# A change to a kernel

A Trainium2 kernel in raw Bass. Each change is traced through the code before it is run; then its result is given, and at the end why.

## The inputs

From the reference program:

~~~python
D_MODEL = 1024
BATCH = 1
SEQ = 256
DEPTH = 2
N_A = DEPTH // 2
N_B = DEPTH - N_A
CONV_W = 3
HEAD_DIM = 64
N_HEADS = D_MODEL // HEAD_DIM
N_KV_HEADS = 4
GROUP = N_HEADS // N_KV_HEADS
WINDOW = 128
BLOCK = 128
ROT_DIM = HEAD_DIM // 4
ROPE_THETA = 500000.0
D_FF = ((8 * D_MODEL // 3 + 255) // 256) * 256
EPS = 1e-6
NEG = -1e30
DEPTH_2 = 1
MLA_HEADS = 8
Q_LORA_RANK = 256
KV_LORA_RANK = 128
QK_NOPE_DIM = 64
QK_ROPE_DIM = 32
V_HEAD_DIM = 64
MLA_SCALE = (QK_NOPE_DIM + QK_ROPE_DIM) ** -0.5
Q_BLOCK = 128
RET_HEADS = 8
RET_HEAD_DIM = 64
RET_CHUNK = 128
D_MIX = MLA_HEADS * V_HEAD_DIM + RET_HEADS * RET_HEAD_DIM
D_FF_2 = 2816
ROPE_THETA_2 = 10000.0
IN_SIZES = (Q_LORA_RANK, KV_LORA_RANK, QK_ROPE_DIM,
            RET_HEADS * RET_HEAD_DIM, RET_HEADS * RET_HEAD_DIM,
            RET_HEADS * RET_HEAD_DIM, RET_HEADS * RET_HEAD_DIM)
D_IN = sum(IN_SIZES)
SPLIT_POINTS = tuple(int(s) for s in np.cumsum(IN_SIZES)[:-1])
_drawn_inputs = setup_inputs
def setup_inputs(seed=0):
    out = dict(first_inputs(seed))
    for name, value in second_inputs(seed + 1).items():
        if name != "x":
            out[name + "_2"] = value
    return out
def setup_inputs(seed=0):
    import zlib
    import numpy as np
    out = dict(_drawn_inputs(seed))
    spreads = {}
    factors = {'b_sinks': 4.022,
     'ffn1_norm_2': 8.0,
     'mix_norm_2': 7.213,
     'q_norm_2': 8.0,
     'kv_norm_2': 8.0,
     'ffn2_norm_2': 23.341}
    for name, (base, spread) in spreads.items():
        noise = np.random.default_rng([zlib.crc32(name.encode()), seed]).standard_normal(out[name].shape)
        drawn = base * np.exp(spread * noise) if base else spread * noise
        out[name] = __import__('jax').numpy.asarray(drawn.astype(out[name].dtype))
    for name, factor in factors.items():
        out[name] = (out[name] * factor).astype(out[name].dtype)
    return out
~~~

## The kernel

This version passes the check below. Parts that the changes do not touch are left out, as marked.

~~~python
import math
from contextlib import ExitStack
import numpy as np
import concourse.bass as bass
from concourse import mybir
F32 = mybir.dt.float32
F32R = mybir.dt.float32r
BF16 = mybir.dt.bfloat16
I32 = mybir.dt.int32
ALU = mybir.AluOpType
ACT = mybir.ActivationFunctionType
AX = mybir.AxisListType
P = 128
D = 1024
KT = D // P
# ... lines 16 to 30 left out
class Phase:
    def __init__(self, mixer, index, first_chunk, first_block):
        self.mixer, self.index = mixer, index
        self.nb, self.cols, self.kd = (8, 384, 1) if mixer else (11, 512, 2)
# ... lines 35 to 54 left out
B_INDEX, C_INDEX, LAST = 2, 5, 7
# ... lines 56 to 83 left out
def walk_prep(step, t, phase):
    step("turn", t, phase)
    step("parts", t, phase)
# ... lines 87 to 89 left out
def walk_block_step(ph, s, shift, step, freed):
# ... lines 91 to 110 left out
    if s == 1:
        step("parts", 1, ph.index)
# ... lines 113 to 140 left out
def walk_last_follower(ph, step, freed):
    b = ph.nb - 1
    g = ph.g_chunk(b)
    early = 0 if ph.mixer else 2
    step("R", g, early, 0)
    step("G", 1, b, 0)
    step("turn", 0, ph.index + 1)
    step("D", 1, b - 1, 0)
    step("parts", 0, ph.index + 1)
    freed += [*range(g + early, g + ph.cg), *range(ph.d_chunk(b - 1), ph.d_chunk(b - 1) + ph.kd)]
    step("T", 1, b, 0)
    if ph.mixer:
        step("Y", 1, b, 0)
    refill(step, freed, 2 if ph.mixer else 3)
def last_product(ph, step, freed):
    step("D", 1, ph.nb - 1, 0)
    step("tail", 1, ph.index)
    freed += range(ph.d_chunk(ph.nb - 1), ph.d_chunk(ph.nb - 1) + ph.kd)
def walk_mixer(ph, step, freed):
# ... lines 160 to 162 left out
    step("tail", 0, ph.index)
    step("join", 0, ph.index)
    walk_last_follower(ph, step, freed)
def walk_ffn_step(ph, s, shift, step, freed, open_end=None):
    step("G", 0, s, shift)
    if s == 0:
        if open_end:
# ... lines 170 to 172 left out
            step("join", 1, ph.index - 1)
            refill(step, freed, 2)
        else:
            walk_prep(step, 1, ph.index)
# ... lines 177 to 179 left out
    if s == 1 and open_end:
        walk_prep(step, 1, ph.index)
# ... lines 182 to 200 left out
def walk_ffn(eng, ph, step, trips, freed, open_end=None):
# ... lines 202 to 204 left out
    with eng.Fori(0, trips) as turn:
# ... lines 206 to 210 left out
    if ph is FFN4:
# ... lines 212 to 216 left out
        step("finish",)
        return
    step("D", 0, last, 0)
    step("tail", 0, ph.index)
    step("join", 0, ph.index)
    step("T", 1, last - 1, 0)
    walk_last_follower(ph, step, freed)
def walk_attention(step, freed, open_end):
# ... lines 225 to 237 left out
    step("second", 0)
    projects(0, 0, range(1, 4))
    step("join", 1, FFN1.index)
    project(1, 0, 0)
    walk_prep(step, 1, B_INDEX)
    refill(step, freed)
    projects(1, 0, range(1, 4))
    step("second", 1)
    step("rope", 0, 0)
# ... lines 247 to 254 left out
    step("S", 0)
    refill(step, freed, 1)
    step("E", 0)
    step("rope", 1, 0)
# ... lines 259 to 263 left out
    step("rope", 0, 1)
# ... lines 265 to 267 left out
    step("S", 1)
# ... lines 269 to 277 left out
    step("S", 2)
# ... lines 279 to 285 left out
    step("rope", 1, 1)
    step("PT", 2, 0)
    step("PT", 2, 1)
    step("S", 3)
# ... lines 290 to 301 left out
    step("S", 4)
# ... lines 303 to 305 left out
    for kt in range(3, 6):
# ... lines 307 to 311 left out
    step("S", 5)
    step("E", 5)
    step("PV", 4)
    for kt in range(6, 8):
# ... lines 316 to 321 left out
    step("tail", 0, B_INDEX)
# ... lines 323 to 327 left out
    step("join", 0, B_INDEX)
    output(1, 4)
    refill(step, freed, 1)
    walk_prep(step, 0, B_INDEX + 1)
    for kt in range(5, 7):
        output(1, kt)
    refill(step, freed, 4)
def walk_latent(step, freed, open_end):
# ... lines 336 to 350 left out
    step("join", 1, FFN3.index)
    refill(step, freed, 1)
    projects(0, 0, range(1, 4))
    walk_prep(step, 1, C_INDEX)
    refill(step, freed)
    projects(1, 0)
    step("LAT", 0)
# ... lines 358 to 364 left out
    step("LAT", 1)
# ... lines 366 to 387 left out
    for v in range(1, 8):
# ... lines 389 to 394 left out
        if v in (2, 6):
            step("VC", v // 4)
        if v == 4:
            step("RROPE", 1, 1)
        if v in (2, 4, 6):
            step("decay", v // 2 - 1)
# ... lines 401 to 410 left out
    for hd in range(3, 6):
        step("decay", hd)
# ... lines 413 to 417 left out
    step("decay", 6)
# ... lines 419 to 421 left out
    step("decay", 7)
# ... lines 423 to 439 left out
    step("GNvar", 0)
# ... lines 441 to 446 left out
    step("GNvar", 1)
# ... lines 448 to 460 left out
    for kt in range(4, 8):
        output(0, kt)
    step("tail", 0, C_INDEX)
    step("join", 0, C_INDEX)
    for kt in range(4, 6):
        output(1, kt)
    refill(step, freed, 1)
    walk_prep(step, 0, C_INDEX + 1)
    for kt in range(6, 8):
        output(1, kt)
    step("tail", 1, C_INDEX)
    step("join", 1, C_INDEX)
    refill(step, freed, 2)
def walk(eng, step):
# ... lines 475 to 478 left out
    step("parts", 0, 0)
# ... lines 480 to 493 left out
    def end_of_attention():
        step("O", 1, KT - 1)
        freed.append(B_WO + KT - 1)
        step("tail", 1, B_INDEX)
    walk_ffn(eng, FFN1, lambda *a: step(*a, ph=FFN1), 4, freed, lambda: end_of(MIX))
    walk_attention(lambda *a: step(*a, ph=None), freed, lambda: end_of(FFN1))
    walk_ffn(eng, FFN2, lambda *a: step(*a, ph=FFN2), 4, freed, end_of_attention)
    walk_ffn(eng, FFN3, lambda *a: step(*a, ph=FFN3), 4, freed, lambda: end_of(FFN2))
    walk_latent(lambda *a: step(*a, ph=None), freed, lambda: end_of(FFN3))
    walk_ffn(eng, FFN4, lambda *a: step(*a, ph=FFN4), 3, freed)
def two_pi_parts():
    parts, rest = [], 2 * math.pi
    for _ in range(5):
        unit = 2.0 ** (math.floor(math.log2(rest)) - 6)
        parts.append(math.floor(rest / unit) * unit)
        rest -= parts[-1]
    return parts
def build(nc, x_in, stream, consts_in, table_in, pos_in, posts_in, out):
    with ExitStack() as ctx:
        def sem(name):
            return ctx.enter_context(nc.semaphore(name))
        def rows2(name):
            return [sem(f"{name}{t}") for t in range(2)]
# ... lines 517 to 528 left out
        xTh = [place(f"xTh{t}", [P, KT, P], F32R) for t in range(2)]
        xTl = [place(f"xTl{t}", [P, KT, P], F32R) for t in range(2)]
# ... lines 531 to 552 left out
        hg = [place(f"hg{t}", [P, D], F32) for t in range(2)]
# ... lines 554 to 566 left out
        x2h = [place(f"x2h{t}", [P, KT, P], F32R) for t in range(2)]
        x2l = [place(f"x2l{t}", [P, KT, P], F32R) for t in range(2)]
# ... lines 569 to 624 left out
        cos2 = cosT.rearrange("p (t f) -> p t f", t=2)
        sin2 = sinT.rearrange("p (t f) -> p t f", t=2)
        lg_r2, lg_ax, lg_e, lg_s, lg_z, lg_p, lg = (decay_t[:, i, :] for i in range(7))
        pD = [ctx.enter_context(nc.psum_tensor(f"pD{t}", [P, D], F32)) for t in range(2)]
        pG = [ctx.enter_context(nc.psum_tensor(f"pG{t}", [P, 512], F32)) for t in range(2)]
        pT = [ctx.enter_context(nc.psum_tensor(f"pT{t}", [P, 512], F32)) for t in range(2)]
        w_loaded = [sem(f"w_loaded{i}") for i in range(RAW)]
        early_loaded = [sem(f"early_loaded{i}") for i in range(EARLY)]
        w_high_done = sem("w_high_done")
        w_split = sem("w_split")
        w_freed = sem("w_freed")
        first_loaded = [sem(f"first_loaded{i}") for i in range(FIRST)]
        first_done1, warm_ready = sem("first_done1"), sem("warm_ready")
        x0_loaded, x1_loaded = sem("x0_loaded"), sem("x1_loaded")
        ident_loaded, tables_loaded = sem("ident_loaded"), sem("tables_loaded")
        post_loaded = sem("post_loaded")
        out_by_act, out_by_dve, out_stored = sem("out_by_act"), sem("out_by_dve"), sem("out_stored")
# ... lines 642 to 648 stand in the diff
        cuT_ready, conv_done, ah_ready, aT_ready = (rows2(n) for n in ("cuT_ready", "conv_done", "ah_ready", "aT_ready"))
        halo_zero = sem("halo_zero")
        aB_ready, aF_moved = rows2("aB_ready"), rows2("aF_moved")
        q_done0 = sem("q_done0")
        qkv_ready, rope_done, qkT_psum = rows2("qkv_ready"), sem("rope_done"), rows2("qkT_psum")
        kqT_act, kqT_dve = rows2("kqT_act"), rows2("kqT_dve")
        s_done, sm_ready, p_ready, pn_ready = sem("s_done"), sem("sm_ready"), sem("p_ready"), sem("pn_ready")
        sink_set = sem("sink_set")
        pT_psum, pT_ready, pv_done = sem("pT_psum"), sem("pT_ready"), sem("pv_done")
        aoh_ready, aoT_ready = (rows2(n) for n in ("aoh_ready", "aoT_ready"))
        x_done0, u_done0 = sem("x_done0"), sem("u_done0")
        x_out, lat_ss, lr_ready = rows2("x_out"), sem("lat_ss"), sem("lr_ready")
        latT_psum, latf_ready, lath_ready, latT_ready = (sem(n) for n in ("latT_psum", "latf_ready", "lath_ready", "latT_ready"))
        u_out, mqk_ready, mT_psum = rows2("u_out"), rows2("mqk_ready"), sem("mT_psum")
        mqT_ready, mkT_ready = rows2("mqT_ready"), rows2("mkT_ready")
        ms_psum, mmax_ready, mp_ready = sem("ms_psum"), sem("mmax_ready"), sem("mp_ready")
        mpT_psum, mpT_ready, mpv_done = sem("mpT_psum"), sem("mpT_ready"), sem("mpv_done")
        mn_ready, vm_ready, vc_ready = sem("mn_ready"), sem("vm_ready"), sem("vc_ready")
        rrope_done = rows2("rrope_done")
        rT_psum, rqT_ready, rkT_ready = sem("rT_psum"), sem("rqT_ready"), sem("rkT_ready")
        dm_exp, dm_ready = sem("dm_exp"), sem("dm_ready")
        rs_psum, sd_ready, rpv_done = sem("rs_psum"), sem("sd_ready"), sem("rpv_done")
        rgate, silu_ready = sem("rgate"), sem("silu_ready")
        gn_var, gn_r, gs_ready = sem("gn_var"), sem("gn_r"), sem("gs_ready")
        sq_ready, var_psum, ros_ready, yo_ready = sem("sq_ready"), sem("var_psum"), sem("ros_ready"), sem("yo_ready")
        catT_psum, cath_ready, catT_ready = (rows2(n) for n in ("catT_psum", "cath_ready", "catT_ready"))
        trig_ready, sincos_ready = sem("trig_ready"), sem("sincos_ready")
        pool_chain, ve_chain = sem("pool_chain"), sem("ve_chain")
        ax_ready, e_ready, lg_ready = sem("ax_ready"), sem("e_ready"), sem("lg_ready")
        def slot(c):
            return c % RING * CHUNK
        def raw_of(c):
            if RAW <= c < RAW + EARLY:
                return early[:, (c - RAW) * CHUNK:(c - RAW + 1) * CHUNK]
# ... lines 683 to 690 stand in the diff
            return b == (ph.nb - 1 if t else 0)
        def network(ph):
            return (FFN1, FFN2, FFN3, FFN4).index(ph)
        def turned_act(ph, t, b):
            if turned_by_pe(ph, t, b):
                return pT[t][:, 0:256].rearrange("p (k a r) -> p k a r", k=2, a=4)
            return aF[t][:].rearrange("p (a k r) -> p k a r", a=4, k=2)
        def moved_block(ph, t, b, shift):
            return network(ph) * (ph.nb - 1) + b + t + shift * (RING // (ph.cg + ph.kd))
        def branch_done(eng, t, k, half):
            if half == 0:
                eng.wait_ge(d_half[t], k + 1)
            elif t == 0:
                eng.wait_ge(d_done0, k + 1)
            else:
                eng.wait_ge(w_freed, [FFN1.first_chunk, B_FIRST, FFN2.first_chunk, FFN3.first_chunk,
                                      C_FIRST, FFN4.first_chunk, N_CHUNKS][k])
# ... lines 708 to 715 left out
        def proj_done(eng, j, t):
            if t == 0:
                eng.wait_ge(q_done0, j + 1)
            else:
                eng.wait_ge(w_freed, B_FIRST + 4 * (j + 1))
        def x_product(eng, i, t):
            if t == 0:
                eng.wait_ge(x_done0, i + 1)
            else:
                eng.wait_ge(w_freed, C_X[i] + 4)
        block = ctx.enter_context(nc.Block())
        @block.sync
        def _(sp):
# ... lines 729 to 758 left out
            def finish(ph):
                for ready, count, t, half in ((out_by_act, 1, 0, 0), (out_by_act, 2, 0, 1), (out_by_dve, 1, 1, 1)):
                    sp.wait_ge(ready, count)
                    sp.dma_start(out_half(t, half), hg[t][:, 512 * half:512 * half + 512]).then_inc(out_stored, 16)
                sp.wait_ge(out_stored, 64)
            steps = dict(start=start, fill=fill, R=refill, V=V, finish=finish)
            walk(sp, lambda name, *a, ph=None: steps[name](*a, ph) if name in steps else None)
        @block.gpsimd
        def _(pool):
# ... lines 768 to 783 left out
            def tables():
# ... lines 785 to 789 left out
                for unit in (4096.0, 1.0):
                    link(pool.tensor_scalar(kang, ang, 1.0 / (unit * 2 * math.pi), magic, ALU.mult, ALU.add))
                    link(pool.tensor_scalar(kang, kang, magic, None, ALU.subtract))
# ... lines 793 to 798 left out
                link(pool.tensor_scalar(cang, cang, 3.1415925, -3.1415925, ALU.min, ALU.max))
                pool.tensor_scalar(ang, ang, 3.1415925, -3.1415925, ALU.min, ALU.max).then_inc(trig_ready, 1)
                dec = table[:, T_DECAY:T_DECAY + 16]
                link(pool.tensor_scalar(lg_r2, dec, -1.0, 0.0, ALU.mult, ALU.max))
                link(pool.tensor_scalar(lg_ax, dec, 0.0, None, ALU.max))
                pool.tensor_tensor(lg_ax, lg_ax, lg_r2, ALU.add).then_inc(ax_ready, 1)
            def log_decays():
                pool.wait_ge(e_ready, 1)
                link(pool.tensor_scalar(lg_s, lg_e, 2.0, None, ALU.add))
                link(pool.tensor_tensor(lg_s, lg_s, one_neg, ALU.pow))
                link(pool.tensor_tensor(lg_s, lg_s, lg_e, ALU.mult))
                link(pool.tensor_tensor(lg_z, lg_s, lg_s, ALU.mult))
                link(pool.tensor_scalar(lg_p, lg_z, 1.0 / 17, 1.0 / 15, ALU.mult, ALU.add))
                for n in (13, 11, 9, 7, 5, 3, 1):
                    link(pool.tensor_tensor(lg_p, lg_p, lg_z, ALU.mult))
                    link(pool.tensor_scalar(lg_p, lg_p, 1.0 / n, None, ALU.add))
                link(pool.tensor_tensor(lg_p, lg_p, lg_s, ALU.mult))
# ... lines 816 to 825 stand in the diff
                if t == 1 and p == B_INDEX + 1:
                    log_decays()
            def tail(t, k, ph):
                if k < POST_NORMS:
                    pool.wait_ge(pss_ready[t], 2 * (k + 1))
                    link(pool.tensor_scalar(pms[t], pss[t][:, 0:1], pss[t][:, 1:2], EPS, ALU.add, ALU.add))
                    pool.tensor_tensor(prr[t], pms[t], half_neg[:, 0:1], ALU.pow).then_inc(pr_ready[t], 1)
                    if t == 1:
                        pool.wait_ge(h_ready[0], 2 * (k + 1))
                        pool.wait_ge(h_ready[1], 2 * (k + 1))
                        pool.dma_start(post[:], posts_in[k + 1].partition_broadcast(P)).then_inc(post_loaded, 16)
            def rope(t, part, ph):
                if t == 0 and part == 0:
                    return
                pool.wait_ge(qkv_ready[t], 2 + part)
                n = 8 if part else 12
                qk = qkv[t][:, (1024 if part else 256):(1536 if part else 1024)].rearrange("p (a f) -> p a f", f=HD)
# ... lines 843 to 850 left out
                pool.tensor_tensor(a, tmp[0], tmp[1], ALU.subtract).then_inc(rope_done, 1)
                pool.tensor_tensor(b, tmp[2], tmp[3], ALU.add).then_inc(rope_done, 1)
            def S(n, ph):
# ... lines 854 to 861 left out
            def LAT(t, ph):
# ... lines 863 to 866 left out
            def VC(t, ph):
                pool.wait_ge(vm_ready, t + 1)
                z = rv[t][:].rearrange("p (a f) -> p a f", f=HD)
                pool.tensor_tensor(z, z, gn[t][:, 0, :].unsqueeze(2).broadcast_to([P, RET_HEADS, HD]), ALU.subtract).then_inc(vc_ready, 1)
            def decay(hd, ph):
                pool.wait_ge(dm_exp, 3 * (hd + 1))
                pool.tensor_tensor(dm[hd][:, P:2 * P], dm[hd][:, P:2 * P], dtmp[hd % 2][:], ALU.mult).then_inc(dm_ready, 1)
            def GNvar(part, ph):
                g = gn[part]
                pool.wait_ge(gn_var, part + 1)
                pool.tensor_tensor(g[:, 3, :], g[:, 2, :], half_neg, ALU.pow).then_inc(gn_r, 1)
            def finish(ph):
                def weighted(t, cols):
                    return pool.tensor_tensor(hg[t][:, cols], h[t][:, cols], post[:, cols], ALU.mult)
                pool.wait_ge(post_loaded, 16 * (POST_NORMS + 1))
                pool.wait_ge(end_m, 1)
                pool.tensor_tensor(rr[0], ms[0], half_neg[:, 0:1], ALU.pow).then_inc(end_r, 1)
                pool.wait_ge(h_ready[1], 2 * FFN4.index + 1)
# ... lines 885 to 891 stand in the diff
                    steps[name](*args, ph)
            walk(NoLoop(), lambda name, *a, ph=None: None if name in in_loop else step(name, *a, ph=ph))
        @block.scalar
        def _(sc):
            def split_high(c, static, shift):
                if RAW <= static < RAW + EARLY:
                    sc.wait_ge(early_loaded[static - RAW], 16)
                else:
                    loads = static // RAW + 1 - (EARLY // RAW if static >= RAW else 0)
                    sc.wait_ge(w_loaded[static % RAW], 16 * loads + shift * (16 * RING // RAW))
                if static >= RING:
                    sc.wait_ge(w_freed, c - RING + 1)
                sc.activation(w_high[:, slot(static):slot(static) + CHUNK], raw_of(static), ACT.Copy).then_inc(w_high_done, 1)
            def refill(first, n, shift, ph):
                for c in range(first + RING, first + RING + n):
                    if c < N_CHUNKS:
                        split_high(c + shift * RING, c, shift)
# ... lines 909 to 914 left out
                for c in range(first, first + n):
                    split_high(c, c, 0)
            def square(t, p, half):
                if p == 0:
                    sc.wait_ge(x1_loaded if t else x0_loaded, 16)
                else:
                    sc.wait_ge(h_ready[t], 2 * (p - 1) + half + 1)
                cols = slice(512 * half, 512 * half + 512)
                sc.activation(junk[t][:, cols], h[t][:, cols], ACT.Square, scale=D ** -0.5,
                              accum_out=ss[t][:, half:half + 1]).then_inc(ss_ready[t], 1)
            def high_parts(t, high, n):
                for half in range(2):
                    sc.wait_ge(hg_ready[t], n + half + 1)
                    sc.activation(high[t][:, 4 * half:4 * half + 4, :].rearrange("p k r -> p (k r)"),
                                  hg[t][:, 512 * half:512 * half + 512], ACT.Copy).then_inc(xh_ready[t], 1)
            def turn(t, p, ph):
                square(t, p, 0)
# ... lines 932 to 942 stand in the diff
                left, right, third, fourth = slice(0, 512), slice(512, 1024), slice(512, 768), slice(768, 1024)
                square(0, LAST, 0)
                square(0, LAST, 1)
                square(1, LAST, 0)
                sc.wait_ge(h_ready[1], 2 * (LAST - 1) + 2)
                sc.activation(junk[1][:, third], h[1][:, third], ACT.Square, scale=D ** -0.5,
                              accum_out=ss[1][:, 1:2]).then_inc(ss_ready[1], 1)
                sc.wait_ge(h_ready[1], 2 * (LAST - 1) + 3)
                sc.activation(junk[1][:, fourth], h[1][:, fourth], ACT.Square, scale=D ** -0.5,
                              accum_out=ss_end).then_inc(ss_ready[1], 1)
                sc.wait_ge(end_r, 1)
                scaled(0, left).then_inc(out_by_act, 1)
                scaled(0, right).then_inc(out_by_act, 1)
                sc.wait_ge(end_w, 1)
                sc.wait_ge(end_r, 2)
                scaled(1, left).then_inc(out_by_act, 1)
                sc.wait_ge(out_by_act, 3)
                sc.dma_start(out_half(1, 0), hg[1][:, left]).then_inc(out_stored, 16)
            def tail(t, k, ph):
# ... lines 962 to 967 left out
            def G(t, b, shift, ph):
# ... lines 969 to 971 left out
                elif ph.mixer and b == 0:
# ... lines 973 to 975 left out
                if b == 0:
                    sc.wait_ge(r_ready[t], ph.index + 1)
                sc.activation(gate[t][:], pG[t][:, 0:256], ACT.Copy if ph.mixer else ACT.Silu,
                              scale=rr[t]).then_inc(gate_ready[t], 1)
            def T(t, b, shift, ph):
                if ph.mixer:
# ... lines 982 to 1008 left out
            def proj(j, t, c, ph):
                if c == 3:
                    proj_done(sc, j, t)
                    if j == 0:
                        sc.wait_ge(r_ready[t], B_INDEX + 1)
# ... lines 1014 to 1040 left out
            def AT(t, a, ph):
                sc.wait_ge(pv_done, 3 * a + (3 if t else 1))
                sc.activation(xTh[t][:, 4 * a:4 * a + 4, :].rearrange("p k r -> p (k r)"),
                              pv_bank(t, a), ACT.Copy).then_inc(aoh_ready[t], 1)
            def X(i, t, c, ph):
                if c == 3 and i < 4:
                    x_product(sc, i, t)
                    if i == 0:
                        sc.wait_ge(r_ready[t], C_INDEX + 1)
                    dst = [lat[t][:], rqk[t][:, 0:512], rqk[t][:, 512:1024], rv[t][:]][i]
                    sc.activation(dst, pD[t][:, 0:LATENT if i == 0 else 512], ACT.Copy, scale=rr[t]).then_inc(x_out[t], 1)
            def LAT(t, ph):
# ... lines 1053 to 1098 left out
            def decay(hd, ph):
# ... lines 1100 to 1118 left out
            def MAT(t, ph):
                x_product(sc, 4, t)
                sc.wait_ge(mpv_done, 4 * (t + 1))
                sc.activation(xTh[t][:, 0:4, :].rearrange("p k r -> p (k r)"), pD[t][:, 512:1024], ACT.Copy).then_inc(cath_ready[t], 1)
# ... lines 1123 to 1128 left out
            def RY(t, ph):
                sc.wait_ge(yo_ready, t + 1)
                sc.activation(xTh[t][:, 4:8, :].rearrange("p k r -> p (k r)"), yo[t][:], ACT.Copy).then_inc(cath_ready[t], 1)
            steps = dict(start=start, exp_table=exp_table, fill=fill, R=refill, turn=turn, parts=parts, second=second, finish=finish,
                         tail=tail, G=G, T=T, Y=Y, proj=proj, QKT=QKT, E=E, PT=PT, AT=AT, X=X, LAT=LAT, U=U, MT=MT, ME=ME, MPT=MPT, RT=RT, decay=decay, gate=gate_r, silu=silu, MAT=MAT, SQ=SQ, RY=RY)
            walk(sc, lambda name, *a, ph=None: steps[name](*a, ph) if name in steps else None)
        @block.vector
        def _(ve):
# ... lines 1137 to 1142 left out
            def split_low(c, static):
                ve.wait_ge(w_high_done, c + 1)
                ve.tensor_tensor(w_low[:, slot(static):slot(static) + CHUNK], raw_of(static),
                                 w_high[:, slot(static):slot(static) + CHUNK].bitcast(F32), ALU.subtract).then_inc(w_split, 1)
            def refill(first, n, shift, ph):
                for c in range(first + RING, first + RING + n):
                    if c < N_CHUNKS:
                        split_low(c + shift * RING, c)
            def start(ph):
                ve.memset(warm[:], 0.0).then_inc(warm_ready, 1)
                ve.wait_ge(ident_loaded, 16)
            def sinks():
                ve.wait_ge(tables_loaded, 48)
                chain(ve.tensor_scalar(nsink[:], table[:, T_SINK:T_SINK + 16], -1.0, None, ALU.mult))
            def fill(first, n, ph):
                for c in range(first, first + n):
                    split_low(c, c)
            def gained(t, col, n):
                for half in range(2):
                    ve.wait_ge(hT_psum[t], n + half + 1)
                    g = feats[:, col + 4 * half:col + 4 * half + 4].unsqueeze(2).broadcast_to([P, 4, P])
# ... lines 1164 to 1186 stand in the diff
                def added(t, cols, branch):
                    return ve.scalar_tensor_tensor(h[t][:, cols], branch, 0.5, h[t][:, cols],
                                                   ALU.mult, ALU.add).then_inc(h_ready[t], 1)
                def weighted(t, cols):
                    return ve.tensor_tensor(hg[t][:, cols], h[t][:, cols], post[:, cols], ALU.mult)
                ve.wait_ge(post_loaded, 16 * (POST_NORMS + 1))
                for half, cols in enumerate((left, right)):
                    branch_done(ve, 0, k, half)
                    added(0, cols, pD[0][:, cols])
                    ve.wait_ge(h_ready[0], 2 * k + half + 1)
                    chain(weighted(0, cols))
                joined()
                branch_done(ve, 1, k, 0)
                added(1, left, pD[1][:, left])
                ve.wait_ge(ss_ready[0], 2 * (LAST + 1))
                ve.tensor_scalar(ms[0], ss[0][:, 0:1], ss[0][:, 1:2], EPS, ALU.add, ALU.add).then_inc(end_m, 1)
                ve.wait_ge(d_quarter, 1)
# ... lines 1204 to 1213 left out
                ve.scalar_tensor_tensor(hg[1][:, right], h[1][:, right], rr[1], post[:, right],
                                        ALU.mult, ALU.mult).then_inc(out_by_dve, 1)
            def tail(t, k, ph):
                if k < POST_NORMS:
                    ve.wait_ge(post_loaded, 16 * (k + 1))
                    for half in range(2):
                        cols = slice(512 * half, 512 * half + 512)
                        ve.wait_ge(pss_ready[t], 2 * k + half + 1)
                        chain(ve.tensor_tensor(hg[t][:, cols], pD[t][:, cols], post[:, cols], ALU.mult))
            def join(t, k, ph):
# ... lines 1224 to 1226 left out
                for half in range(2):
# ... lines 1228 to 1230 left out
                    branch, factor = (hg, prr[t]) if k < POST_NORMS else (pD, 1.0 if k == C_INDEX else 0.5)
                    ve.scalar_tensor_tensor(h[t][:, cols], branch[t][:, cols], factor, h[t][:, cols],
                                            ALU.mult, ALU.add).then_inc(h_ready[t], 1)
            def G(t, b, shift, ph):
                n = ph.first_block + b + 1 + shift * (RING // (ph.cg + ph.kd))
                ve.wait_ge(gate_ready[t], n)
                if ph.mixer:
# ... lines 1238 to 1248 left out
            def T(t, b, shift, ph):
                n = ph.first_block + b + 1 + shift * (RING // (ph.cg + ph.kd))
                if ph.mixer:
# ... lines 1252 to 1261 left out
                else:
                    ve.wait_ge(ah_ready[t], n)
                    ve.tensor_tensor(aTl[t][:].rearrange("p k (a r) -> p k a r", a=4), turned_act(ph, t, b),
                                     aTh[t][:].rearrange("p k (a r) -> p k a r", a=4).bitcast(F32), ALU.subtract).then_inc(aT_ready[t], 1)
            def Y(t, b, shift, ph):
                ve.wait_ge(ah_ready[t], ph.first_block + b + 1)
                ve.tensor_tensor(aTl[t][:, 0, :], yT[t][:], aTh[t][:, 0, :].bitcast(F32), ALU.subtract).then_inc(aT_ready[t], 1)
            def rope(t, part, ph):
# ... lines 1270 to 1278 left out
                ve.tensor_tensor(a, rtmp[0][:], rtmp[1][:], ALU.subtract).then_inc(rope_done, 1)
# ... lines 1280 to 1284 left out
            def S(n, ph):
# ... lines 1286 to 1306 left out
            def AT(t, a, ph):
                ve.wait_ge(aoh_ready[t], a + 1)
                ve.tensor_tensor(xTl[t][:, 4 * a:4 * a + 4, :].rearrange("p k r -> p (k r)"), pv_bank(t, a),
                                 xTh[t][:, 4 * a:4 * a + 4, :].rearrange("p k r -> p (k r)").bitcast(F32),
                                 ALU.subtract).then_inc(aoT_ready[t], 1)
            def LAT(t, ph):
# ... lines 1313 to 1316 left out
                ve.tensor_tensor(latTl[:], latf[:], latTh[:].bitcast(F32), ALU.subtract).then_inc(latT_ready, 1)
# ... lines 1318 to 1341 left out
            def sums(x1, x2, tmp):
                joined()
                chain(ve.tensor_tensor(x1, tmp[0], tmp[1], ALU.subtract))
# ... lines 1345 to 1377 left out
            def VC(t, ph):
# ... lines 1379 to 1398 left out
            def GNvar(part, ph):
# ... lines 1400 to 1412 left out
            def MAT(t, ph):
                ve.wait_ge(cath_ready[t], 1)
                ve.tensor_tensor(xTl[t][:, 0:4, :].rearrange("p k r -> p (k r)"), pD[t][:, 512:1024],
                                 xTh[t][:, 0:4, :].rearrange("p k r -> p (k r)").bitcast(F32), ALU.subtract).then_inc(catT_ready[t], 1)
            def RL(t, ph):
                ve.wait_ge(cath_ready[t], 2)
                ve.tensor_tensor(xTl[t][:, 4:8, :].rearrange("p k r -> p (k r)"), yo[t][:],
                                 xTh[t][:, 4:8, :].rearrange("p k r -> p (k r)").bitcast(F32), ALU.subtract).then_inc(catT_ready[t], 1)
            steps = dict(start=start, fill=fill, R=refill, turn=turn, parts=parts, second=second, finish=finish, tail=tail, join=join, G=G, V=V, T=T, Y=Y,
                         rope=rope, QKT=QKT, S=S, N=N, AT=AT, LAT=LAT, U=U, RROPE=RROPE, RSUM=RSUM, MT=MT, MS=MS, MN=MN, VC=VC, RT=RT, RM=RM, GNvar=GNvar, GNout=GNout,
                         MAT=MAT, RY=RY, RL=RL)
            walk(ve, lambda name, *a, ph=None: steps[name](*a, ph) if name in steps else None)
        @block.tensor
        def _(pe):
# ... lines 1427 to 1438 left out
            def first(t, kt0, kt1, ph):
                for kt in range(kt0, kt1):
                    if kt % 4 == 0:
                        pe.wait_ge(hg_ready[t], kt // 4 + 1)
# ... lines 1443 to 1445 left out
                    mm = pe.matmul(pG[t][:, 0:MIX.cols], hg[t][:, kt * P:(kt + 1) * P],
                                   first_w[:, kt * MIX.cols:(kt + 1) * MIX.cols], start=kt == 0, stop=kt == KT - 1)
                if kt1 == KT:
                    mm.then_inc(first_done1 if t else g_done0, 1)
            def turn(t, p, ph):
                for kt in range(KT):
                    if kt % 4 == 0:
                        if p == 0:
                            pe.wait_ge(x1_loaded if t else x0_loaded, 16)
                        else:
                            pe.wait_ge(h_ready[t], 2 * (p - 1) + kt // 4 + 1)
                    mm = turned((pG, pT)[kt // 4][t][:, kt % 4 * P:(kt % 4 + 1) * P], h[t][:, kt * P:(kt + 1) * P])
                    if kt % 4 == 3:
                        mm.then_inc(hT_psum[t], 1)
            def G(t, b, shift, ph):
                if ph.mixer and b == 0:
                    return
                c0 = ph.g_chunk(b)
                have = 0
                if b and not ph.mixer:
# ... lines 1466 to 1472 stand in the diff
                    mm = three_passes(pG[t][:, 0:ph.cols], xTh[t][:, kt, :], xTl[t][:, kt, :], slot(c0 + kt * ph.cols // CHUNK) + kt * ph.cols % CHUNK, ph.cols,
                                      kt == 0, kt == KT - 1)
                    have = need
                    if t == 1 and (kt + 1) * ph.cols // CHUNK > kt * ph.cols // CHUNK:
                        mm.then_inc(w_freed, 1)
                    if t == 0 and kt == KT - 1:
                        mm.then_inc(g_done0, 1)
            def T(t, b, shift, ph):
                if not ph.mixer and not turned_by_pe(ph, t, b):
                    return
                pe.wait_ge(act_ready[t], ph.first_block + b + 1)
                if ph.mixer:
                    turned(pT[t][:, 0:P], gate[t][:, 0:P])
                    turned(pT[t][:, P:2 * P], act[t][:, 0:P]).then_inc(actT_psum[t], 1)
                else:
                    turned(pT[t][:, 0:P], act[t][:, 0:P])
                    turned(pT[t][:, P:2 * P], act[t][:, P:2 * P]).then_inc(actT_psum[t], 1)
# ... lines 1490 to 1501 left out
                    mm = three_passes(pD[t][:, 512 * half:512 * half + 512], aTh[t][:, k, :], aTl[t][:, k, :],
                                      slot(c) + 512 * half, 512, b == 0 and k == 0, last and k == ph.kd - 1)
                    if t == 1 and half == 1:
                        mm.then_inc(w_freed, 1)
                    elif last and k == ph.kd - 1:
                        mm.then_inc(d_done0 if half else d_half[t], 1)
                for quarter in (2, 3) if ends else ():
                    dst = pT[0][:, 0:256] if quarter == 3 else pD[1][:, 512:768]
                    for k in range(ph.kd):
                        mm = three_passes(dst, aTh[t][:, k, :], aTl[t][:, k, :], slot(ph.d_chunk(b) + k) + 256 * quarter, 256,
                                          quarter == 3 and k == 0, k == ph.kd - 1)
                        if quarter == 3:
                            mm.then_inc(w_freed, 1)
                        elif k == ph.kd - 1:
                            mm.then_inc(d_quarter, 1)
            def proj(j, t, c, ph):
# ... lines 1518 to 1526 stand in the diff
                for i in range(2):
                    kt = 2 * c + i
                    mm = three_passes(dst, high[t][:, kt, :], low[t][:, kt, :], slot(w) + 512 * i, 512, kt == 0, kt == KT - 1)
                if t == 1:
                    mm.then_inc(w_freed, 1)
                elif c == 3:
                    mm.then_inc(q_done0, 1)
            def QKT(t, part, ph):
                pe.wait_ge(rope_done, 2 * (2 * part + t + 1))
                if part == 0:
                    for i in range(2):
                        mm = turned(pD[t][:, P * i:P * (i + 1)], qkv[t][:, 256 + P * i:256 + P * (i + 1)])
                    mm.then_inc(qkT_psum[t], 1)
                for i in range(4):
                    first = 512 + 512 * part + P * i
                    mm = turned((pG[t][:] if part else pD[t][:, 512:1024])[:, i * P:(i + 1) * P], qkv[t][:, first:first + P])
                mm.then_inc(qkT_psum[t], 1)
# ... lines 1544 to 1550 stand in the diff
                if n in (3, 4):
                    pe.wait_ge(kqT_dve[t], 2)
                if n >= 1:
                    pe.wait_ge(sm_ready, 2 * n)
                for x in range(count):
                    for p in range(2):
                        part = slice(HD * p, HD * p + HD)
                        mm = pe.matmul(pT[p][:, P * keys * x:P * keys * (x + 1)], qT[t][part, 4 * a + first + x, :],
                                       kT[part, a, 0:P * keys], start=True, stop=True)
                mm.then_inc(s_done, 1)
            def PT(n, p, ph):
                count, keys = heads_of(n)[3:]
                pe.wait_ge(pn_ready, 2 * n + p + 1)
                if n in (2, 3) and p == 0:
                    pe.wait_ge(aoT_ready[n - 2], 1)
                for kt in range(keys):
                    for x in range(count):
# ... lines 1568 to 1582 left out
            def out_product(t, kt, w):
                for half in range(2):
                    mm = three_passes(pD[t][:, 512 * half:512 * half + 512], xTh[t][:, kt, :], xTl[t][:, kt, :],
                                      slot(w) + 512 * half, 512, kt == 0, kt == KT - 1)
                    if kt == KT - 1 and half == 0:
                        mm.then_inc(d_half[t], 1)
                if t == 1:
                    mm.then_inc(w_freed, 1)
                elif kt == KT - 1:
                    mm.then_inc(d_done0, 1)
            def O(t, kt, ph):
                if kt % 4 == 0:
                    pe.wait_ge(aoT_ready[t], kt // 4 + 1)
                if kt == 0 and t == 1:
                    turned_copied(SETS - 2)
                if t == 0:
                    pe.wait_ge(w_split, B_WO + kt + 1)
                out_product(t, kt, B_WO + kt)
# ... lines 1601 to 1607 stand in the diff
                if t == 0:
                    pe.wait_ge(w_split, w + 1)
                for k in range(2):
                    kt = 2 * c + k
                    mm = three_passes(pD[t][:, 0:n], xTh[t][:, kt, :], xTl[t][:, kt, :], slot(w) + 512 * k, n, kt == 0, kt == KT - 1)
                if t == 1:
                    mm.then_inc(w_freed, 1)
                elif c == 3:
                    mm.then_inc(x_done0, 1)
            def LAT_(t, ph):
                pe.wait_ge(x_out[t], 1)
                for k in range(3):
                    mm = turned(pD[t][:, 512 + P * k:512 + P * (k + 1)], lat[t][:, P * k:P * (k + 1)])
                mm.then_inc(latT_psum, 1)
            def U(t, ph):
                pe.wait_ge(latT_ready, t + 1)
                if t == 1:
# ... lines 1625 to 1631 stand in the diff
                        pe.wait_ge(w_split, w + 1)
                    for half in range(2):
                        if k < 2:
                            mm = three_passes((pG, pT)[half][0][:, 0:384], latTh[:, k, :], latTl[:, k, :], slot(w) + 384 * half, 384,
                                              k == 0, k == 1)
                        else:
                            mm = three_passes((pG, pT)[half][1][:], latTh[:, k, :], latTl[:, k, :], slot(w) + 512 * half, 512, True, True)
                    if t == 1:
                        mm.then_inc(w_freed, 1)
                if t == 0:
                    mm.then_inc(u_done0, 1)
            def MT(t, ph):
                pe.wait_ge(mqk_ready[t], 2)
                for i, src in enumerate((mq, mk)):
                    for hd in range(MLA_HEADS):
                        mm = turned((pG, pT)[hd // 4][i][0:QK, hd % 4 * P:(hd % 4 + 1) * P], src[:, hd, :])
                    mm.then_inc(mT_psum, 1)
# ... lines 1649 to 1738 left out
            steps = dict(start=start, turn=turn, first=first, G=G, D=Dn, T=T, proj=proj, QKT=QKT, S=S, PT=PT, PV=PV, O=O, X=X, LAT=LAT_,
                         U=U, MT=MT, MS=MS, MPT=MPT, MPV=MPV, RT=RT, RS=RS, RPV=RPV, VAR=VAR, GT=GT, Oc=Oc)
            walk(pe, lambda name, *a, ph=None: steps[name](*a, ph) if name in steps else None)
# ... lines 1742 to 1744 left out
def weight_chunks(w):
    parts = []
# ... lines 1747 to 1751 left out
    def blocks(ph, inputs, output):
        found = {}
        wide = ph.cols // len(inputs)
        for b in range(ph.nb):
# ... lines 1756 to 1758 left out
            for k in range(ph.kd):
                q = np.arange(P)
                rows = P * b + q if ph.mixer else 2 * P * b + 64 * (q % 4) + 32 * k + q // 4
                found[ph.d_chunk(b) + k] = output[rows]
        parts.extend(found[c] for c in sorted(found))
# ... lines 1764 to 1771 left out
    parts.extend(sliced(np.concatenate([kv[:, 256:], kv[:, :256]], axis=1)))
    order = [head_at(i, p) for i in range(PAIRS) for p in range(2)]
    q = w["b_w_q"][0].reshape(D, HEADS, HD)[:, order, :].reshape(D, D)
    for j in range(2):
        parts.extend(sliced(q[:, 512 * j:512 * j + 512]))
    parts.extend(w["b_w_o"][0].reshape(HEADS, HD, D)[order].reshape(KT, P, D))
# ... lines 1778 to 1780 left out
    parts.extend(sliced(w_in[:, 0:LATENT], 512 - LATENT))
    uq, ukv = w["w_uq_2"][0], w["w_ukv_2"][0].reshape(KV_RANK, MLA_HEADS, 2, HD)
    pad = np.zeros((P, CHUNK - uq.shape[1]), uq.dtype)
    for i in range(4):
        if i == 2:
            parts.extend(np.concatenate([uq[P * k:P * (k + 1)], pad], axis=1) for k in range(2))
            parts.append(ukv.transpose(0, 2, 1, 3).reshape(P, CHUNK))
        parts.extend(sliced(w_in[:, LATENT + 512 * i:LATENT + 512 * (i + 1)]))
    parts.extend(w["w_o_2"][0].reshape(KT, P, D))
    blocks(FFN4, [w["ffn2_w_gate_2"][0], w["ffn2_w_up_2"][0]], w["ffn2_w_down_2"][0])
    return np.ascontiguousarray(np.stack(parts))
# ... lines 1792 to 1836 left out
~~~

## The check

Each version is built for the chip and then run in the instruction-level simulator with its race detector on. The run must end, and the outputs must be finite and agree with the reference within bounds. A version can fail by a data race, a semaphore race, a deadlock, NaN or inf, wrong values, a read of memory that it has not written, or a refusal by the build. The simulator fills memory that was never written with NaN and refuses most reads of bytes that still belong to an earlier tile.

## Change 1, to the kernel above

~~~diff
--- before.py
+++ after.py
@@ -642,7 +642,7 @@
         d_quarter, end_m, end_r, end_w = sem("d_quarter"), sem("end_m"), sem("end_r"), sem("end_w")
         h_ready, ss_ready, r_ready = (rows2(n) for n in ("h_ready", "ss_ready", "r_ready"))
         pss_ready, pr_ready = (rows2(n) for n in ("pss_ready", "pr_ready"))
-        hT_psum, hg_ready, xh_ready, xT_ready = (rows2(n) for n in ("hT_psum", "hg_ready", "xh_ready", "xT_ready"))
+        hT_psum, hg_ready, xh_ready, xT_left, xT_right = (rows2(n) for n in ("hT_psum", "hg_ready", "xh_ready", "xT_left", "xT_right"))
         g_done0, d_done0 = sem("g_done0"), sem("d_done0")
         d_half = rows2("d_half")
         gate_ready, act_ready, actT_psum = (rows2(n) for n in ("gate_ready", "act_ready", "actT_psum"))
@@ -683,8 +683,11 @@
             return raw[:, c % RAW * CHUNK:(c % RAW + 1) * CHUNK]
         def out_half(t, half):
             return out[P * t:P * (t + 1), 512 * half:512 * half + 512]
-        def xT_base(p):
-            return 2 * p + (2 if p > B_INDEX else 0)
+        def x_number(p, second=0):
+            return p + second + (1 if p > B_INDEX else 0)
+        def x_made(eng, t, number, halves=(0, 1)):
+            for half in halves:
+                eng.wait_ge((xT_left, xT_right)[half][t], number + 1)
         def freed_by(ph, b, out_part):
             return ph.d_chunk(b) + ph.kd if out_part else ph.g_chunk(b) + ph.cg
         def turned_by_pe(ph, t, b):
@@ -816,10 +819,21 @@
                 link(pool.tensor_scalar(lg_p, lg_p, 2.0, None, ALU.mult))
                 link(pool.tensor_tensor(lg_p, lg_p, lg_r2, ALU.add))
                 pool.tensor_scalar(lg, lg_p, -1.0, None, ALU.mult).then_inc(lg_ready, 1)
+            def low_right(t, high, low, number):
+                pool.wait_ge(xh_ready[t], 2 * number + 2)
+                pool.tensor_tensor(low[t][:, 4:8, :].rearrange("p k r -> p (k r)"), hg[t][:, 512:1024],
+                                   high[t][:, 4:8, :].rearrange("p k r -> p (k r)").bitcast(F32),
+                                   ALU.subtract).then_inc(xT_right[t], 1)
+            def second(t, ph):
+                low_right(t, x2h, x2l, x_number(B_INDEX, 1))
             def parts(t, p, ph):
+                if p > 0:
+                    low_right(t, xTh, xTl, x_number(p))
                 pool.wait_ge(ss_ready[t], 2 * (p + 1))
                 link(pool.tensor_scalar(ms[t], ss[t][:, 0:1], ss[t][:, 1:2], EPS, ALU.add, ALU.add))
                 pool.tensor_tensor(rr[t], ms[t], half_neg[:, 0:1], ALU.pow).then_inc(r_ready[t], 1)
+                if p == 0:
+                    low_right(t, xTh, xTl, x_number(p))
                 if t == 1 and p == 0:
                     load_tables()
                     tables()
@@ -885,7 +899,7 @@
                 weighted(1, slice(0, 512)).then_inc(end_w, 1)
                 pool.wait_ge(end_m, 2)
                 pool.tensor_tensor(rr[1], ms[1], half_neg[:, 0:1], ALU.pow).then_inc(end_r, 1)
-            steps = {f.__name__: f for f in (start, parts, finish, tail, rope, S, LAT, VC, decay, GNvar)}
+            steps = {f.__name__: f for f in (start, parts, second, finish, tail, rope, S, LAT, VC, decay, GNvar)}
             in_loop = ("G", "D", "T", "Y", "R")
             def step(name, *args, ph=None):
                 if name in steps:
@@ -932,11 +946,11 @@
                 if p == 0:
                     square(t, p, 1)
             def parts(t, p, ph):
-                high_parts(t, xTh, xT_base(p))
+                high_parts(t, xTh, 2 * x_number(p))
                 if p > 0:
                     square(t, p, 1)
             def second(t, ph):
-                high_parts(t, x2h, xT_base(B_INDEX) + 2)
+                high_parts(t, x2h, 2 * x_number(B_INDEX, 1))
             def scaled(t, cols):
                 return sc.activation(hg[t][:, cols], hg[t][:, cols], ACT.Copy, scale=rr[t])
             def finish(ph):
@@ -1164,23 +1178,21 @@
                     ve.tensor_tensor(hg[t][:, 512 * half:512 * half + 512].rearrange("p (k r) -> p k r", k=4),
                                      (pG, pT)[half][t][:].rearrange("p (k r) -> p k r", k=4), g,
                                      ALU.mult).then_inc(hg_ready[t], 1)
-            def low_parts(t, high, low, n):
-                for half in range(2):
-                    ve.wait_ge(xh_ready[t], n + half + 1)
-                    ve.tensor_tensor(low[t][:, 4 * half:4 * half + 4, :].rearrange("p k r -> p (k r)"),
-                                     hg[t][:, 512 * half:512 * half + 512],
-                                     high[t][:, 4 * half:4 * half + 4, :].rearrange("p k r -> p (k r)").bitcast(F32),
-                                     ALU.subtract).then_inc(xT_ready[t], 1)
+            def low_left(t, high, low, number):
+                ve.wait_ge(xh_ready[t], 2 * number + 1)
+                ve.tensor_tensor(low[t][:, 0:4, :].rearrange("p k r -> p (k r)"), hg[t][:, 0:512],
+                                 high[t][:, 0:4, :].rearrange("p k r -> p (k r)").bitcast(F32),
+                                 ALU.subtract).then_inc(xT_left[t], 1)
             def turn(t, p, ph):
                 if p == 1 and t == 0:
                     sinks()
                 gained(t, GAIN[p], 2 * p)
             def parts(t, p, ph):
-                low_parts(t, xTh, xTl, xT_base(p))
+                low_left(t, xTh, xTl, x_number(p))
             def second(t, ph):
-                ve.wait_ge(xT_ready[t], xT_base(B_INDEX) + 2)
+                x_made(ve, t, x_number(B_INDEX))
                 gained(t, GAIN["q"], 2 * B_INDEX)
-                low_parts(t, x2h, x2l, xT_base(B_INDEX) + 2)
+                low_left(t, x2h, x2l, x_number(B_INDEX, 1))
             def finish(ph):
                 k = FFN4.index
                 left, right, fourth = slice(0, 512), slice(512, 1024), slice(768, 1024)
@@ -1466,7 +1478,7 @@
                     pe.wait_ge(act_ready[t], ph.first_block + b + shift * (RING // (ph.cg + ph.kd)))
                 for kt in range(KT):
                     if b == 0 and kt % 4 == 0:
-                        pe.wait_ge(xT_ready[t], xT_base(ph.index) + kt // 4 + 1)
+                        x_made(pe, t, x_number(ph.index), (kt // 4,))
                     need = ((kt + 1) * ph.cols - 1) // CHUNK + 1
                     if need > have and t == 0:
                         pe.wait_ge(w_split, c0 + need + shift * RING)
@@ -1518,9 +1530,9 @@
                 dst = pG[t][:] if j == 2 else pD[t][:, 512 * j:512 * j + 512]
                 high, low = (x2h, x2l) if j else (xTh, xTl)
                 if c % 2 == 0:
-                    pe.wait_ge(xT_ready[t], xT_base(B_INDEX) + (2 if j else 0) + c // 2 + 1)
+                    x_made(pe, t, x_number(B_INDEX, 1 if j else 0), (c // 2,))
                 if j == 2 and c == 0:
-                    pe.wait_ge(xT_ready[t], xT_base(B_INDEX) + 4)
+                    x_made(pe, t, x_number(B_INDEX, 1))
                 w = B_FIRST + 4 * j + c
                 if t == 0:
                     pe.wait_ge(w_split, w + 1)
@@ -1544,7 +1556,7 @@
             def S(n, ph):
                 t, a, first, count, keys = heads_of(n)
                 if n == 0:
-                    pe.wait_ge(xT_ready[1], xT_base(B_INDEX) + 4)
+                    x_made(pe, 1, x_number(B_INDEX, 1))
                 if n in (0, 1):
                     pe.wait_ge(kqT_act[t], 1)
                     pe.wait_ge(kqT_dve[t], 1)
@@ -1601,7 +1613,7 @@
             def X(i, t, c, ph):
                 n = LATENT if i == 0 else 512
                 if i == 0 and c % 2 == 0:
-                    pe.wait_ge(xT_ready[t], xT_base(C_INDEX) + c // 2 + 1)
+                    x_made(pe, t, x_number(C_INDEX), (c // 2,))
                 if c == 0 and i > 0:
                     pe.wait_ge(x_out[t], i)
                 w = C_X[i] + c
@@ -1625,7 +1637,7 @@
                     pe.wait_ge(mqT_ready[0], 2)
                     pe.wait_ge(mkT_ready[0], 2)
                 else:
-                    pe.wait_ge(xT_ready[1], xT_base(C_INDEX) + 2)
+                    x_made(pe, 1, x_number(C_INDEX))
                 for k in range(3):
                     w = C_U + k
                     if t == 0:
~~~

### Trace

1. The hunks, in order:
- Semaphores: `xT_ready` (2 rows) becomes `xT_left` and `xT_right` (2 rows each).
- Helpers: `xT_base` becomes `x_number` and `x_made`.
- Pool: new `low_right`, called from `second` and `parts`. It reads `hg[t][:, 512:1024]` and high `[:, 4:8, :]`, and writes low `[:, 4:8, :]`.
- Pool step table: `second` is added.
- Scalar: `high_parts` counts use `2 * x_number`.
- Vector: `low_parts` becomes `low_left`, left half only. `second` waits through `x_made`.
- Tensor: waits in `G`, `proj`, `S`, `X` and `U` are renamed.

2. Counts. The old base was 2p, plus 2 for p > 2. The new one is 2 * x_number: p=0 gives 0, p=2 gives 4, second gives 2*3=6, p=3 gives 2*(3+1)=8, p=5 gives 12. The old values were 0, 4, 6, 8, 12. Each side semaphore gets one increment per number, so "number + 1" is the right threshold. `low_left` waits for 2n+1 and `low_right` for 2n+2 on `xh_ready`, matching the scalar order left, right. The counts close.

3. Semaphore race? `xT_left` is raised only by the vector engine and `xT_right` only by Pool. No two engines share an increment, so this closes on the two `then_inc` lines.

4. Operand legality. `hg`, `xTh`, `xTl`, `x2h` and `x2l` come as [P, ...] tensors that matmul takes as operands or `place` makes, so they are in SBUF. `low_right` touches no PSUM, which Pool could not reach according to the Trainium skill (PSUM page). It is elementwise on equal partitions, so each Q7 core uses only its own 16 partitions. The form is the vector engine's old one. Closed.

5. Deadlock around `second`? Pool's order is parts(0,2), tail(1,1), second(0), parts(1,2), second(1). Pool tail(1,1) waits for `h_ready[1]` at 4, raised by vector join(1,1). The vector engine runs second(0) before that join, and its `x_made(ve, 0, 2)` needs `xT_right[0]` >= 3 from Pool parts(0,2), which is earlier than tail(1,1). The join needs `pr_ready[1]`, raised in Pool tail before its `h_ready` wait. Of the two halves, PE proj j=1, c=0 waits only for the left, `xT_left[0]` >= 4; c=2 waits for the right half, after the join. No cycle is seen here.

6. Deadlock in `parts`? For p > 0 Pool waits for `xh_ready` before `ss_ready`. Scalar `parts` does `high_parts` first, then the second square, with no wait on `r_ready` between. For p = 0 both squares run in `turn`. The orders agree. Pool parts(1,0) now puts `load_tables` behind `xh_ready[1]` >= 2; the place of `exp_table` in the walk is left out, so nothing is claimed from it.

7. Overwriting `hg` while Pool still reads it? In `second`, the vector engine rewrites `hg` only after `x_made(ve, t, x_number(B_INDEX))`, both halves. In feed-forward phases PE G(t,0) waits for both halves, and later `tail` writes follow products of that PE queue through `pss_ready`. These close where PE itself waited for `xT_right`. That makes the PE waits the thing to enumerate.

8. PE waits for the right half, by phase. Feed-forward: `x_made(pe, t, x_number(ph.index), (kt // 4,))` under `if b == 0 and kt % 4 == 0`. Attention: `proj`, with c=0 for left and c=2 for right. Latent: `X` with i=0. Mixer, p=0: `G` begins with `if ph.mixer and b == 0: return`. Block 0 uses `first`, which multiplies `hg` by `first_w`. Blocks 1 to 7 enter the kt loop with b >= 1, so `b == 0` is false and `x_made` is never called. Does PE have any other order with the mixer's low parts?

9. Mixer G(t,1), kt = 4..7, runs `three_passes(pG[t]..., xTh[t][:, kt, :], xTl[t][:, kt, :], ...)`. It reads `xTl[t][:, 4:8, :]`, now written by Pool. Before the change the vector engine wrote it in `parts`, and its later increments (`w_split`, and the gate chain for the mixer) followed that write on the strict FIFO vector queue. A PE wait on one of those covered both halves. Now such an increment covers only kt 0..3. `xh_ready` or scalar increments cover the high part, not Pool's subtraction.

10. Could an unprinted PE line wait for `xT_right`? The name is new, and lines outside the diff are unchanged, so they cannot wait for it. What remains is an indirect chain through another Pool increment issued after `low_right`.

11. Pool at p = 0, row 1. The sequence is the `ss_ready[1]` wait, `ms`, `rr` with `.then_inc(r_ready[t], 1)`, then `if p == 0: low_right(...)`, then `load_tables()` and `tables()`. Scalar G(1,0) waits for `r_ready[1]` >= 1, then raises `gate_ready[1]`; vector and PE follow. That increment precedes `low_right`, so the whole chain can go on with `xTl[1][:, 4:8, :]` unwritten. For p > 0 `low_right` stands before the `r_ready` increment, but the mixer is p = 0.

12. Later Pool increments: `trig_ready` and `ax_ready` come from `tables`. `tables_loaded` is awaited by the vector engine in `sinks`, called at `turn(0, 1)`, the end of the mixer. Pool has no `G`, `T`, `Y`, `D` or `R` step, so nothing from Pool enters mixer blocks 1 to 7. Pool's next `tail` is at the mixer's end. For row 1, therefore, G(1,1) reads with no order after Pool's write.

13. Row 0: G(0,1) has the same missing wait. Pool's `r_ready[1]` follows low_right(0) in Pool's stream and could order some row 0 reads after a row 1 gate, depending on the left-out mixer walk. Row 1 has no such cover, so the finding does not depend on row 0.

14. Is the gap only nominal? Pool starts when `xh_ready[1]` reaches 2, as the vector engine starts on other work, and the block-0 gate path runs beside it. Even if Pool usually finishes first, no semaphore states it. If PE came first it would be reading bytes that nothing has written, itself a failure of the check; if Pool came first, the race detector has an unordered write and read of the same SBUF bytes.

15. Weighing. Counts, legality, `second`, attention, latent and feed-forward waits close. The mixer relied on the vector queue to carry both low halves to PE, and the move to Pool breaks this for `xTl[1][:, 4:8, :]` (write in `low_right(1, xTh, xTl, 0)`, read in mixer G(1,1), kt 4..7). The forecast is a data race in the first phase, with a read of unwritten bytes only a possible other form of it.

Verdict before the run: it fails with a data race (chance of passing: 7 in 100).

### Result

The version failed with a data race.

~~~text
RaceCondition: Single-core race (core 0)
READ(xTl0_54) without proper synchronization with prior op WRITE(xTl0_54) which is Pool instruction #13, but this READ is only synchronized with Pool instructions through #12.
Prior Instruction I-1185 :  PL TensorTensor wait:S[xh_ready0]>=2 out=[dt.float32r@xTl0_54_set+512:[[1024, 128], [1, 512]]] in=[dt.float32@hg0_84_set+512:[[1024, 128], [1, 512]], dt.float32@xTh0_52_set+512:[[1024, 128], [1, 512]]] op=AluOpType.subtract  update:S[xT_right0]++1
Current Instruction I-4897 :  PE Matmult out=[dt.float32@pG0_set:[[512, 128], [1, 384]]] in=[dt.float32r@w_high_50_set+1536:[[12288, 128], [1, 384]], dt.float32r@xTl0_54_set+512:[[1024, 128], [1, 128]]] start_tensor_calc=False stop_tensor_calc=False tile_size=(128, 128) tile_position=(0, 0) 
~~~

## Trying a fix

Step 8 found the missing wait, and step 13 the row. `xTl0_54+512` is `xTl[0][:, 4, :]`; slot offset 1536 = 4 * 384 and `pG0` fit kt = 4 of G(0, 1). Pool #13 is `low_right`. Block 1 is the first reader, so it must wait, in both rows.

~~~diff
--- before.py
+++ after.py
@@ -1478,5 +1478,5 @@
                     pe.wait_ge(act_ready[t], ph.first_block + b + shift * (RING // (ph.cg + ph.kd)))
                 for kt in range(KT):
-                    if b == 0 and kt % 4 == 0:
+                    if b == (1 if ph.mixer else 0) and kt % 4 == 0:
                         x_made(pe, t, x_number(ph.index), (kt // 4,))
                     need = ((kt + 1) * ph.cols - 1) // CHUNK + 1
~~~

In mixer block 1, PE now waits for `xT_left[t]` and `xT_right[t]` at 1 before each half, and later blocks follow on the PE queue. The same wait orders Pool's read of `hg` before the tail rewrites it. Pool's `low_right` needs only the scalar high parts, so a deadlock is unlikely. A buffer reuse in left-out lines that relied on the old vector order is the remaining risk. Chance of passing: 86 in 100.

The patched version passed the check.

The run confirms that the wait removes the reported race and brings no deadlock or wrong value in the simulator; the patched version was not run on a chip. The patch cures the fault and keeps the move to Pool. What it rules out, that kt 4 to 7 of mixer block 1 start before `low_right` ends, was the fault itself. The reading "fit kt = 4 of G(0, 1)" rests partly on left-out lines, since `g_chunk` and the values of `CHUNK` and `RING`, which `slot` uses, are not printed.

## Why change 1 failed

The deciding rule, from the architecture page of the Trainium skill, is that engines synchronize only through semaphores. Before the change the vector engine wrote both halves, and a later vector increment that PE awaited likely covered them; the chain itself is partly unprinted. After the change Pool writes the right half, and the reported read in row 0 is ordered only after Pool instruction #12, the one before `low_right`. On a chip PE could read stale low parts; that harm was not run.

The trace in hindsight. Step 8 decided it, by finding that `x_made` is not called for mixer blocks 1 to 7; steps 9 to 11 added the lost cover and the `r_ready` increment that precedes `low_right`. The finding was rested on row 1 in steps 12 and 15, whereas the race was reported in row 0. The statements of steps 12 and 13 that nothing from Pool enters mixer blocks 1 to 7 and that row 1 has no cover went further than the printed lines: the mixer walk and the place of `exp_table` are left out, and the message shows nothing about row 1. That settles the doubt of step 13: `r_ready[1]` did not cover the reported row 0 read. Step 5 leaned on partly left-out walk lines; the pass of the patched version shows no deadlock there in the simulator. Step 9's account of the earlier cover also rested on left-out lines.

To carry over. When half of a producer's work moves to another engine, list every consumer that had no wait of its own and was covered only by the old engine's later increments, including phases whose first block skips the wait.
